# A change to a kernel

A Trainium2 kernel in raw Bass. Each change is traced through the code before it is run; then its result is given, and at the end why.

## The inputs

From the reference program:

~~~python
D_MODEL = 1024
BATCH = 1
SEQ = 256
DEPTH = 2
N_A = DEPTH // 2
N_B = DEPTH - N_A
HEAD_DIM = 64
MIX_WIDTH = D_MODEL
MEM_HEADS = 4
MEM_WIDTH = MEM_HEADS * HEAD_DIM
MEM_LEN = 256
CONV_CH = MIX_WIDTH - MEM_WIDTH
CONV_K = 3
NSA_HEADS = CONV_CH // HEAD_DIM
NSA_KV_GROUPS = 2
NSA_HPG = NSA_HEADS // NSA_KV_GROUPS
N_BRANCH = 3
NSA_Q_WIDTH = NSA_HEADS * HEAD_DIM
NSA_GATE_WIDTH = NSA_HEADS * N_BRANCH
CMP_LEN = 32
CMP_STRIDE = 16
CMP_HIDDEN = 256
SEL_BLOCK = 64
SEL_TOPK = 16
N_LOCAL_SEL = 2
WINDOW = 512
Q_BLOCK = 128
REL_BUCKETS = 32
REL_MAX_DIST = 1024
FF_DIM = 4 * D_MODEL
EPS = 1e-6
NEG = -1e30
FORCE_SCORE = 1e4
DEPTH_2 = 1
CHUNK = 64
NORM_EPS = 1e-6
RWKV_HEAD = 64
RWKV_WIDTH = D_MODEL
RWKV_HEADS = RWKV_WIDTH // RWKV_HEAD
DECAY_LORA = 64
AAA_LORA = 64
GATE_LORA = 128
RWKV_GN_EPS = 64e-5
RWKV_SPLITS = (RWKV_WIDTH, 2 * RWKV_WIDTH, 3 * RWKV_WIDTH, 3 * RWKV_WIDTH + DECAY_LORA, 3 * RWKV_WIDTH + DECAY_LORA + AAA_LORA)
SSD_WIDTH = 2 * D_MODEL
def setup_inputs(seed=0):
    out = dict(first_inputs(seed))
    for name, value in second_inputs(seed + 1).items():
        if name != "x":
            out[name + "_2"] = value
    return out
def setup_inputs(seed=0):
    import zlib
    import numpy as np
    out = dict(_drawn_inputs(seed))
    spreads = {}
    factors = {'b_q_gain': 5.214,
     'k_gain': 3.906,
     'mem_norm': 4.303,
     'mem_q_gain': 8.0,
     'mem_k_gain': 4.683,
     'b_gate_2': 3.558,
     'rwkv_w_decay_2': 4.713,
     'rwkv_k_k_2': 8.729,
     'rwkv_ln_g_2': 5.847,
     'rwkv_ln_b_2': 8.0,
     'ssd_norm_g_2': 3.428,
     'b_router_group_2': 38.469,
     'b_router_expert_2': 42.945,
     'cmp_pos': 2.811,
     'rwkv_r_k_2': 4.353,
     'ffn_norm_g_2': 4.361}
    for name, (base, spread) in spreads.items():
        noise = np.random.default_rng([zlib.crc32(name.encode()), seed]).standard_normal(out[name].shape)
        drawn = base * np.exp(spread * noise) if base else spread * noise
        out[name] = jnp.asarray(drawn.astype(out[name].dtype))
    for name, factor in factors.items():
        out[name] = (out[name] * factor).astype(out[name].dtype)
    return out
~~~

## The kernel

This version passes the check below. Parts that the changes do not touch are left out, as marked.

~~~python
from contextlib import ExitStack, contextmanager
import numpy as np
import concourse.bass as bass
from concourse import mybir
F32 = mybir.dt.float32
F32R = mybir.dt.float32r
BF16 = mybir.dt.bfloat16
I32 = mybir.dt.int32
ALU = mybir.AluOpType
ACT = mybir.ActivationFunctionType
AX = mybir.AxisListType
P = 128
S = 256
NT = S // P
D = 1024
KD = D // P
HD = 64
# ... lines 18 to 20 left out
NH = CONV_CH // HD
# ... lines 22 to 25 left out
M = 256
# ... lines 27 to 29 left out
NC = S // CMP_S - 1
# ... lines 31 to 33 left out
RC = RW // P
LORA = 64
CT = 64
CH = S // CT
# ... lines 38 to 45 left out
NE, NG, EPG, DE = 32, 4, 8, 512
RING = 4
SLOTS = 64
FAR = 1024.0
UC = 512
# ... lines 51 to 55 left out
def constants():
    i = np.arange(P)
    parts = {}
# ... lines 59 to 73 left out
    hot[np.where(y >= 0, bucket_of(y), NBK), np.arange(512)] = 1
    parts["hot"] = hot
    parts["headsel"] = np.arange(2)[None, :] == (i // HD)[:, None]
    parts["cmp_rows"] = (i[:, None] + P * np.arange(NT)[None, :]) >= CMP_L - 1
# ... lines 78 to 85 stand in the diff
        at[k] = (n, n + v.shape[1])
        n += v.shape[1]
    return np.concatenate([np.asarray(v, np.float32) for v in parts.values()], 1), at
class Chain:
    def __init__(self, eng, sem):
        self.eng, self.sem, self.n = eng, sem, 0
    def __call__(self, ins):
        self.n += 1
        ins.then_inc(self.sem, 1)
        self.eng.wait_ge(self.sem, self.n)
# ... lines 96 to 103 left out
        self.src = []
# ... lines 105 to 109 left out
        for n, src in enumerate(self.src):
# ... lines 111 to 114 left out
        _, kc, cols = self.src[n]
# ... lines 116 to 120 left out
        src, kc, cols = self.src[n]
        before = [u for u in range(n - RING, -1, -RING) if self.src[u] is not None][:1]
        if before and before[0] in self.done:
# ... lines 124 to 130 left out
def program(nc, a, out, at, dumps=()):
    with ExitStack() as ctx:
        seen = {}
        def sb(name, shape, dt=F32, on=None):
            seen[name] = seen.get(name, 0) + 1
            name = name if seen[name] == 1 else f"{name}_{seen[name]}"
            return (on or ctx).enter_context(nc.sbuf_tensor(name, shape, dt))
        used, cooling = [], []
        def sem(name):
            used.append(nc.alloc_semaphore(name=f"{name}_{len(seen)}_{len(used)}"))
            return used[-1]
# ... lines 142 to 150 left out
        def meeting():
            with nc.Block() as block:
                yield block
            end_stage()
        ps = ctx.enter_context(nc.psum_tensor("ps", [P, 8, 512], F32))
# ... lines 156 to 160 left out
        def c_(name):
            lo, hi = at[name]
            return const[:, lo:hi]
        ident = c_("ident")
# ... lines 165 to 170 left out
                    def _(sp):
                        sp.dma_start(dd, t[tuple(slice(None) for _ in t.shape)]).then_inc(ds, 16)
                        sp.wait_ge(ds, 16)
# ... lines 174 to 183 left out
        def columns(w, c0, c1, rows=D):
# ... lines 185 to 223 left out
        def stage(name, n_jobs, produce, consume, on_vector=lambda j: j % 2 == 0, uses=(), loads=()):
# ... lines 225 to 241 left out
                def _(dve):
                    chain = Chain(dve, chain_v)
                    for j in range(n_jobs):
                        if on_vector(j):
                            dve.wait_ge(full, j + 1)
                            consume(dve, j, bank(j), chain, True).then_inc(free_v, 1)
                @block.scalar
                def _(act):
                    chain = Chain(act, chain_a)
                    for j in range(n_jobs):
                        if not on_vector(j):
                            act.wait_ge(full, j + 1)
                            consume(act, j, bank(j), chain, False).then_inc(free_a, 1)
                @block.sync
                def _(sp):
                    for dst, src in loads:
                        sp.dma_start(dst, src).then_inc(loaded, 16)
                    if uses:
                        stream.prefetch(sp, max(dict(uses)) + 1)
                    if loads:
                        sp.wait_ge(loaded, 16 * len(loads))
        def split_stage(name, units, consume, src, pair=None, depth=3, on_vector=lambda j: j % 2 == 0, loads=(),
                        act_then=None, dve_then=None):
# ... lines 265 to 412 left out
        def feature_chunk(pe, u, c0, width, dst, src=None):
# ... lines 414 to 417 left out
        def token_tile(pe, u, c0, width, t, dst, src=None, first=True, last=True):
# ... lines 419 to 454 left out
        gains = sb("gains", [P, sum(n for _, _, n in gain_rows)])
        g_at, r = {}, 0
        for name, _, n in gain_rows:
            g_at[name] = (r, n)
            r += n
        def everywhere(v, n, off=0):
            return bass.AP(v.tensor, v.offset + off, [[0, P], [1, n]])
        def gain(name, i=0, n=HD):
            lo = g_at[name][0] + i
# ... lines 464 to 470 stand in the diff
        mem_v = sb("mem_v", [P, 2, M // P, MW], on=first)
# ... lines 472 to 476 left out
                def _(sp):
                    sp.wait_ge(x_landed, 16)
                    sp.wait_ge(bias_out, 16)
        def setup(mem, rows, table, hb):
            landed = sem("setup_landed")
            turned, taken, cleared = sem("setup_turned"), sem("setup_taken"), sem("setup_cleared")
            n = 0
            with meeting() as block:
                @block.gpsimd
                def _(pool):
                    pool.memset(rows[:, :, :], 0.0).then_inc(cleared, 1)
# ... lines 488 to 521 left out
                def _(pe):
                    pe.wait_ge(cleared, 2)
                    pe.wait_ge(landed, 16 * n)
                    pe.matmul(ps[0:NH, 3, :], table[0:NBK + 1, :], c_("hot")[0:NBK + 1, :],
                              start=True, stop=True).then_inc(turned, 1)
                    for i in range(3):
                        pe.transpose(ps[:, i, 0:P], rows[:, i, :], ident).then_inc(turned, 1)
# ... lines 529 to 537 left out
        def norm(name, src, outs, scaled=None, sync=None):
# ... lines 539 to 585 left out
                    def _(pe):
                        for t in range(NT):
                            pe.wait_ge(scale, 3 + t)
                            for c in range(KD):
                                mm = pe.transpose(ps[:, c, t * P:(t + 1) * P], scaled[:, t, c * P:(c + 1) * P], ident)
                                if t == NT - 1:
                                    mm.then_inc(turned, 1)
                    @block.sync
                    def _(sp):
                        if sync:
                            sync(sp)
# ... lines 597 to 600 left out
                def _(act):
                    for dst, src, sq, st, g, k in items:
                        act.activation(sq, src, ACT.Square).then_inc(sums, 1)
                    for n, (dst, src, sq, st, g, k) in enumerate(items):
                        act.wait_ge(means, 2 * n + 2)
                        act.activation(st[:, 1], st[:, 0], ACT.Sqrt).then_inc(roots, 1)
# ... lines 607 to 636 left out
                def produce(pe, j, bank):
                    layer, t = divmod(j, NT)
                    u = unit["mem_kv"] + layer
                    if t == 0:
                        stream.arrived(pe, u)
                    return token_tile(pe, u, 0, 2 * MW, t, bank, src=memT)
# ... lines 643 to 649 left out
                def turn(pe, j, bank):
                    layer, pair = divmod(j, MW // P)
                    for t in range(NT):
                        mm = pe.transpose(bank[:, t * P:(t + 1) * P], kn[:, layer, t, pair * P:(pair + 1) * P], ident)
                    return mm
# ... lines 655 to 854 left out
        def turn_into(name, src, chunks, dst, dst0=0, scale=None):
            def produce(pe, j, bank):
                for t in range(NT):
                    mm = pe.transpose(bank[:, t * P:(t + 1) * P], src[:, t, j * P:(j + 1) * P], ident)
                return mm
# ... lines 860 to 866 left out
        def turn_into_pair(name, src, chunks, pair, scale=None):
# ... lines 868 to 870 left out
                def _(pe):
                    for c in range(chunks):
                        if c >= 8:
                            pe.wait_ge(left, c - 7)
                        for t in range(NT):
                            mm = pe.transpose(ps[:, c % 8, t * P:(t + 1) * P], src[:, t, c * P:(c + 1) * P], ident)
                        mm.then_inc(turned, 1)
                @block.scalar
                def _(act):
                    for c in range(chunks):
                        act.wait_ge(turned, c + 1)
                        act.activation(pair[0][:, c, :], ps[:, c % 8, 0:S], ACT.Copy, scale=scale(c) if scale else 1.0)\
                            .then_inc(led, 1)
                @block.vector
                def _(dve):
                    for c in range(chunks):
                        dve.wait_ge(led, c + 1)
                        dve.scalar_tensor_tensor(pair[1][:, c, :], ps[:, c % 8, 0:S], scale(c) if scale else 1.0,
                                                 pair[0][:, c, :].bitcast(F32), ALU.mult, ALU.subtract)\
                            .then_inc(left, 1)
# ... lines 891 to 1145 left out
                def turn(pe, j, bank):
                    for k in range(2):
                        mm = pe.transpose(bank[:, k * P:k * P + G * NC], hidden[:, j, k * P:(k + 1) * P],
                                          ident[0:G * NC, 0:G * NC])
                    return mm
# ... lines 1151 to 1213 left out
                    def produce(pe, j, bank):
                        part, t = divmod(j, NT)
                        width = stream.src[u0 + part][2]
                        if t == 0:
                            stream.arrived(pe, u0 + part)
                        return token_tile(pe, u0 + part, 0, width, t, bank[:, 0:width])
# ... lines 1220 to 1327 left out
                    def _(act):
                        for n in range(CH):
                            act.wait_ge(turned, n + 1)
                            act.activation(pair[0][:, :, n * CT:(n + 1) * CT],
                                           ps[:, n].rearrange("p (c s) -> p c s", c=RC), ACT.Copy).then_inc(led, 1)
                    @block.vector
                    def _(dve):
                        for n in range(CH):
                            dve.wait_ge(led, n + 1)
                            part = slice(n * CT, (n + 1) * CT)
                            dve.tensor_tensor(pair[1][:, :, part], ps[:, n].rearrange("p (c s) -> p c s", c=RC),
                                              pair[0][:, :, part].bitcast(F32), ALU.subtract)
# ... lines 1340 to 1565 left out
                def _(pe):
                    for n, (g, p, s) in enumerate(order):
                        if s >= 0:
                            pe.wait_ge(taken, n - 1)
                            products(pe, g, p, s).then_inc(made, 1)
# ... lines 1571 to 1710 left out
        def ssd(u_out):
            HG = SH // SG
            GW = SW // SG
            with ExitStack() as on:
# ... lines 1715 to 1719 left out
                with ExitStack() as on2:
# ... lines 1721 to 1730 left out
                    def consume(eng, j, bank, chain, vector):
# ... lines 1732 to 1736 left out
                        for tap in (2, 1, 0):
                            back = 3 - tap
                            last = eng.scalar_tensor_tensor(d[:, back:], bank[:, 0:S - back],
# ... lines 1740 to 1815 left out
                with meeting() as block:
# ... lines 1817 to 1869 left out
                    def _(dve):
# ... lines 1871 to 1893 left out
                        def inputs(g):
                            if g >= 2:
                                dve.wait_ge(given, (g - 1) * HG)
                            for t in range(NT):
                                last = dve.tensor_tensor(per_head(xdt[:, g % 2, t, :]),
# ... lines 1899 to 1901 left out
                        def finish(g):
                            dve.wait_ge(given, (g + 1) * HG)
                            dve.wait_ge(z_opened, NT * (g + 1))
                            for t in range(NT):
# ... lines 1906 to 1909 left out
                                last = dve.tensor_tensor(u_out[:, t, cols_g], u_out[:, t, cols_g], xd[:, t, :], ALU.mult)
# ... lines 1911 to 1944 left out
        def project(name, u0, src, dst, parts=1, pair=None, depth=3, loads=()):
# ... lines 1946 to 1951 left out
        def merge(by_a, by_b, bias, gates):
            with ExitStack() as on:
# ... lines 1954 to 1963 left out
                split_stage("gate", token_products(ug, 4), lambda eng, j, bank, chain, vector:
                            eng.tensor_tensor(gate_of(j), bank, bias[:, cols_of(j)], ALU.add),
                            hT, on_vector=lambda j: True,
# ... lines 1967 to 1972 left out
        NR = NG + NE
        def router_inputs(on):
            wr = sb("w_router", [P, KD, NR], on=on)
            row = sb("r_gain", [P, D], on=on)
            landed = sem("router_landed")
            def load(sp):
                for lo, w in ((0, a["w_router_group_2"][0]), (NG, a["w_router_expert_2"][0])):
                    n = w.shape[1]
                    sp.dma_start(wr[:, :, lo:lo + n], w.rearrange("(k p) c -> p k c", p=P)).then_inc(landed, 16)
                sp.dma_start(row[:, :], everywhere(a["ffn_norm_g_2"], D)).then_inc(landed, 16)
# ... lines 1983 to 1989 stand in the diff
                t4 = sb("r_t4", [P, NT, NG], on=on)
# ... lines 1991 to 1996 left out
                dense = sb("r_dense", [P, NT, NG, EPG], on=on)
# ... lines 1998 to 2012 stand in the diff
                over = lambda v, shape: v.unsqueeze(2).broadcast_to(shape)
                with meeting() as block:
                    @block.scalar
                    def _(act):
                        act.wait_ge(asked, 1)
                        act.activation(t4[:, :, :], t4[:, :, :], ACT.Exp).then_inc(acted, 1)
                        act.wait_ge(asked, 2)
                        act.activation(pr[:, :, :], pr[:, :, :], ACT.Exp).then_inc(acted, 1)
                    @block.vector
                    def _(dve):
# ... lines 2023 to 2056 left out
                        chain(dve.tensor_tensor(one[:, 0], one[:, 0], over(s1[:, 5, :], shape8), ALU.mult))
                        for t in range(NT):
# ... lines 2059 to 2066 stand in the diff
                    def _(pe):
                        pe.matmul(ps[:, 0, 0:NE], before, flat(mask, 0), start=True, stop=True)
# ... lines 2069 to 2088 stand in the diff
                        dve.wait_ge(counted, 1)
                        r_ = rank[:, :, :].rearrange("p t e -> p (t e)")
                        m_ = mask[:, :].rearrange("p t g e -> p (t g e)")
                        d_ = dense[:, :].rearrange("p t g e -> p (t g e)")
# ... lines 2093 to 2096 left out
                        dve.tensor_scalar(r_, r_, FAR, None, ALU.add).then_inc(ranked, 1)
                        dve.tensor_tensor(l_, l_, d_, ALU.mult).then_inc(ranked, 1)
                        dve.wait_ge(ranked, 2)
# ... lines 2100 to 2121 stand in the diff
            landed_more = [on.enter_context(nc.semaphore(f"moe_landed_{s}")) for s in range(RING)]
            def load(sp):
                for s in range(RING):
# ... lines 2125 to 2131 stand in the diff
            trips = NE // body
            n_slots = 2 * RING
            per_trip = 3 * body // n_slots
            nm = DE // P
# ... lines 2136 to 2160 stand in the diff
                    return buf.rearrange("p (k c) -> p k c", k=4 if n % 3 == 2 else KD)
                def landed(n):
                    s = n % n_slots
                    return stream.sems[s] if s < RING else landed_more[s - RING]
# ... lines 2165 to 2169 left out
                with meeting() as block:
                    @block.tensor
                    def _(pe):
                        def gather(i, b):
                            pe.wait_ge(selected, i * body + (b + 1))
                            for c in range(KD):
# ... lines 2176 to 2192 stand in the diff
                            for k in range(KD):
                                for kind in range(2):
                                    mm = pe.matmul(ps[side(kind), 0, :], h_sel[:, k, :], w[kind][:, k, :],
                                                   start=(k == 0), stop=(k == KD - 1))
# ... lines 2197 to 2202 stand in the diff
                            if not last:
# ... lines 2204 to 2218 stand in the diff
                        for b in range(body):
                            expert(trips - 1, b, last=b == body - 1)
                        scatter(trips - 1, body)
                        close_sums(pe).then_inc(closed, 1)
                    @block.scalar
                    def _(act):
                        def expert(i, b):
                            act.wait_ge(grown, i * body + (b + 1))
                            act.activation(grown_sb[:, :], ps[:, 0], ACT.Copy).then_inc(grown_out, 1)
# ... lines 2228 to 2235 stand in the diff
                        for b in range(body):
                            expert(trips - 1, b)
                    @block.vector
# ... lines 2239 to 2272 stand in the diff
                        for b in range(body):
                            expert(trips - 1, b, last=b == body - 1)
                        dve.wait_ge(closed, 1)
# ... lines 2276 to 2279 left out
                    def _(sp):
                        stream.prefetch(sp, u0)
                        def load(n, i):
# ... lines 2283 to 2286 left out
                            b, kind = divmod(before, 3)
                            sp.wait_ge(lowered if kind == 2 else grown, j * body + (b + 1))
                            sp.dma_start(view(n), views[n % 3][i, n // 3]).then_inc(landed(n), 16)
                        def turn(i, last=False):
                            for b in range(body):
                                for n in range(n_slots + 3 * b, n_slots + 3 * b + 3):
                                    if n < 3 * body:
                                        load(n, i)
# ... lines 2295 to 2321 stand in the diff
            body = 4
            trips = NE // body
# ... lines 2324 to 2327 left out
            grown, opened, hid_ready, downs, weighed, rows_landed = \
                (sem("late_" + s) for s in ("grown", "opened", "hidden", "downs", "weighed", "rows_landed"))
            landed = [sem(f"late_landed_{s}") for s in range(RING)]
# ... lines 2331 to 2335 left out
            with ExitStack() as on:
                gates = sb("late_gates", [P, NE, S], on=on)
# ... lines 2338 to 2342 left out
                with meeting() as block:
# ... lines 2344 to 2385 left out
                    def _(dve):
                        with dve.If(any_late(dve)):
# ... lines 2388 to 2400 left out
                            dve.wait_ge(downs, body * trips + 1)
# ... lines 2402 to 2405 left out
                    def _(sp):
                        def load(n, i):
# ... lines 2408 to 2410 left out
                            else:
                                b, kind = divmod(m % (3 * body), 3)
                                j = i if m >= 0 else i - 1
                                if kind == 2:
                                    sp.wait_ge(downs, j * body + (b + 1))
                                else:
# ... lines 2417 to 2423 stand in the diff
                            with sp.Fori(0, trips - 1) as i:
# ... lines 2425 to 2430 left out
        def final_norm():
            with ExitStack() as on:
                row = sb("final_gain", [P, D], on=on)
# ... lines 2434 to 2436 left out
                landed, sums, scaled, rooted, done = (sem("final_" + s) for s in ("landed", "sums", "scaled", "rooted", "done"))
                stored = sem("stored")
                with meeting() as block:
                    @block.sync
                    def _(sp):
                        sp.dma_start(row[:, :], everywhere(a["final_norm_g_2"], D)).then_inc(landed, 16)
                        for t in range(NT):
                            sp.wait_ge(done, t + 1)
                            sp.dma_start(out[0, t * P:(t + 1) * P, :], y[:, t, :]).then_inc(stored, 16)
                        sp.wait_ge(stored, 16 * NT)
# ... lines 2447 to 2475 left out
                rows = sb("rows", [P, 3, P], on=on2)
# ... lines 2477 to 2510 left out
        with ExitStack() as on:
            flag = sb("late_flag", [1, 1], I32, on=on)
# ... lines 2513 to 2518 stand in the diff
                    wr, row, load_router, router_landed = router_inputs(on3)
                    def loads(sp):
                        load_router(sp)
# ... lines 2522 to 2529 stand in the diff
         "mem_norm mem_w_kv mem_q_gain mem_k_gain w_out mlp_norm w_up w_down attn_norm_g_2 w_in_2 b_gate_2 rwkv_mu_2 "
# ... lines 2531 to 2547 left out
~~~

## The check

Each version is built for the chip and then run in the instruction-level simulator with its race detector on. The run must end, and the outputs must be finite and agree with the reference within bounds. A version can fail by a data race, a semaphore race, a deadlock, NaN or inf, wrong values, a read of memory that it has not written, or a refusal by the build. The simulator fills memory that was never written with NaN and refuses most reads of bytes that still belong to an earlier tile.

## Change 1, to the kernel above

~~~diff
--- before.py
+++ after.py
@@ -78,8 +78,7 @@
     parts["desc4"] = np.broadcast_to(4.0 - np.arange(4), (P, 4))
     parts["desc8"] = np.broadcast_to(8.0 - np.arange(8), (P, 8))
     parts["ones"] = np.ones((P, P))
-    parts["slot_row"] = np.broadcast_to(np.arange(SLOTS), (P, SLOTS))
-    parts["slot_col"] = (i % SLOTS)[:, None]
+    parts["slot_row"] = np.broadcast_to(i % SLOTS, (P, P))
     parts["noughts"] = np.zeros((P, UC))
     at, n = {}, 0
     for k, v in parts.items():
@@ -464,7 +463,7 @@
             return gains[:, lo:lo + n]
         first = ctx.enter_context(ExitStack())
         acs_row = nc.dram_tensor("acs_row", [SH, S], F32, kind="Internal").ap()
-        gate_row = nc.dram_tensor("gate_row", [NE, 3, S], F32, kind="Internal").ap()
+        gate_row = nc.dram_tensor("gate_row", [NE, S], F32, kind="Internal").ap()
         dist_row = nc.dram_tensor("dist_row", [NH, 512], F32, kind="Internal").ap()
         cmp2 = sb("cmp_w2", [P, 2, 2, HD], on=first)
         mem_kT = sb("mem_kT", [P, 2, MW // P, M], on=first)
@@ -1983,7 +1982,7 @@
             def wait(sp):
                 sp.wait_ge(landed, 48)
             return wr, row, load, wait
-        def router(flag, scaled, h_tok, rank, wr, row):
+        def router(flag, scaled, h_tok, rank, wr, row, gate_parts, eye, stored):
             with ExitStack() as on:
                 lg = sb("router_logits", [P, NT, NR], on=on)
                 gsel = sb("r_gsel", [P, NT, NG], on=on)
@@ -1998,15 +1997,40 @@
                 mask = sb("r_mask", [P, NT, NG, EPG], on=on)
                 late = sb("r_late", [P, NT, NE], on=on)
                 late_any = sb("r_late_any", [P, 1], on=on)
-                rows = sb("r_rows", [NE, 3, S], on=on)
+                rows = sb("r_rows", [NE, S], on=on)
                 def produce(pe, j, bank):
                     for k in range(KD):
                         mm = pe.matmul(bank[:, 0:NR], hT[:, k, j * P:(j + 1) * P], wr[:, k, :], start=(k == 0),
                                        stop=(k == KD - 1))
                     return mm
-                stage("router", NT, produce, lambda eng, j, bank, chain, vector:
-                      eng.tensor_tensor(lg[:, j, :], bank[:, 0:NR], gains[:, g_at["b_rg"][0]:g_at["b_rg"][0] + NR],
-                                        ALU.add), on_vector=lambda j: True)
+                summed, made_h, cut = sem("router_summed"), sem("router_h"), sem("router_cut")
+                with meeting() as block:
+                    @block.tensor
+                    def _(pe):
+                        for t in range(NT):
+                            produce(pe, t, ps[:, t]).then_inc(summed, 1)
+                    @block.scalar
+                    def _(act):
+                        for t in range(NT):
+                            act.wait_ge(made_h, t + 1)
+                            act.activation(h_tok[0][:, t, :], scaled[:, t, :], ACT.Copy).then_inc(cut, 1)
+                        for t in range(NT):
+                            act.wait_ge(made_h, NT + t + 1)
+                            act.activation(h_tok[1][:, t, :], scaled[:, t, :], ACT.Copy).then_inc(cut, 1)
+                    @block.vector
+                    def _(dve):
+                        for t in range(NT):
+                            dve.tensor_tensor(scaled[:, t, :], scaled[:, t, :], row[:, :], ALU.mult).then_inc(made_h, 1)
+                        for t in range(NT):
+                            dve.wait_ge(cut, t + 1)
+                            dve.tensor_tensor(scaled[:, t, :], scaled[:, t, :], h_tok[0][:, t, :], ALU.subtract)\
+                                .then_inc(made_h, 1)
+                        for t in range(NT):
+                            dve.wait_ge(summed, t + 1)
+                            dve.tensor_tensor(lg[:, t, :], ps[:, t, 0:NR], gains[:, g_at["b_rg"][0]:g_at["b_rg"][0] + NR],
+                                              ALU.add)
+                            dve.wait_ge(cut, NT + t + 1)
+                            dve.tensor_tensor(h_tok[2][:, t, :], scaled[:, t, :], h_tok[1][:, t, :], ALU.subtract)
                 work, asked, acted = sem("r_work"), sem("r_asked"), sem("r_acted")
                 gl = lg[:, :, 0:NG]
                 shape4, shape8 = [P, NT, NG], [P, NT, EPG]
@@ -2059,8 +2083,8 @@
                             dve.tensor_tensor(dense[:, t], one[:, 0, t, :].unsqueeze(1).broadcast_to([P, NG, EPG]),
                                               gsel[:, t, :].unsqueeze(2).broadcast_to([P, NG, EPG]), ALU.mult)
                 flat = lambda v, t: v[:, t].rearrange("p g e -> p (g e)")
-                counted, ranked, turned, split, taken, stored, work2 = \
-                    (sem("r_" + n) for n in ("counted", "ranked", "turned", "split", "taken", "rows_stored", "work2"))
+                counted, ranked, turned, taken, work2 = \
+                    (sem("r_" + n) for n in ("counted", "ranked", "turned", "taken", "work2"))
                 before = c_("strict_incl")[:, 0:P]
                 with meeting() as block:
                     @block.tensor
@@ -2069,20 +2093,17 @@
                         pe.matmul(ps[:, 0, NE:2 * NE], c_("ones"), flat(mask, 0), start=True, stop=False)
                         pe.matmul(ps[:, 0, NE:2 * NE], before, flat(mask, 1), start=False, stop=True)\
                             .then_inc(counted, 1)
+                        for t in range(NT):
+                            for h in range(2):
+                                pe.matmul(ps[:, 4 + 2 * t + h], ident, x[:, t, h * UC:(h + 1) * UC], start=True,
+                                          stop=False)
                         pe.wait_ge(ranked, 3)
-                        for n, src in enumerate((rank[:, :, :], dense[:, :].rearrange("p t g e -> p t (g e)"), late[:, :, :])):
-                            for t in range(NT):
-                                mm = pe.transpose(ps[0:NE, 1 + n, t * P:(t + 1) * P], src[:, t], ident)
-                            mm.then_inc(turned, 1)
+                        for t in range(NT):
+                            mm = pe.transpose(ps[0:NE, 1, t * P:(t + 1) * P], late[:, t], ident)
+                        mm.then_inc(turned, 1)
                         pe.wait_ge(ranked, 4)
-                        pe.matmul(ps[0:1, 4, 0:1], c_("ones")[:, 0:1], late_any[:, :], start=True, stop=True)\
-                            .then_inc(turned, 1)
-                    @block.scalar
-                    def _(act):
-                        act.wait_ge(split, 1)
-                        act.activation(h_tok[0][:, :, :], scaled[:, :, :], ACT.Copy).then_inc(split, 1)
-                        act.wait_ge(split, 3)
-                        act.activation(h_tok[1][:, :, :], scaled[:, :, :], ACT.Copy).then_inc(split, 1)
+                        pe.matmul(ps[0:1, 0, 2 * NE:2 * NE + 1], c_("ones")[:, 0:1], late_any[:, :], start=True,
+                                  stop=True).then_inc(turned, 1)
                     @block.vector
                     def _(dve):
                         chain = Chain(dve, work2)
@@ -2100,22 +2121,21 @@
                         dve.tensor_reduce(late_any[:, :], l_, AX.X, ALU.max).then_inc(ranked, 1)
                         dve.wait_ge(ranked, 3)
                         dve.tensor_scalar(late_any[:, :], late_any[:, :], 0.0, None, ALU.is_gt).then_inc(ranked, 1)
-                        dve.tensor_tensor(scaled[:, :, :], scaled[:, :, :],
-                                          row[:, :].unsqueeze(1).broadcast_to([P, NT, D]), ALU.mult).then_inc(split, 1)
-                        for n in range(3):
-                            dve.wait_ge(turned, n + 1)
-                            dve.tensor_copy(rows[:, n, :], ps[0:NE, 1 + n, 0:S]).then_inc(taken, 1)
-                        dve.wait_ge(turned, 4)
-                        dve.tensor_copy(flag[:, :], ps[0:1, 4, 0:1])
-                        dve.wait_ge(split, 2)
-                        dve.tensor_tensor(scaled[:, :, :], scaled[:, :, :], h_tok[0][:, :, :], ALU.subtract)\
-                            .then_inc(split, 1)
-                        dve.wait_ge(split, 4)
-                        dve.tensor_tensor(h_tok[2][:, :, :], scaled[:, :, :], h_tok[1][:, :, :], ALU.subtract)
+                        g_ = gate_parts[:, :, :, :].rearrange("p t e i -> p (t e) i")
+                        for i in range(2):
+                            chain(dve.tensor_copy(g_[:, :, i], d_))
+                            chain(dve.tensor_tensor(d_, d_, g_[:, :, i], ALU.subtract))
+                        dve.tensor_copy(g_[:, :, 2], d_)
+                        for t in range(NT):
+                            dve.tensor_copy(eye[:, t, 0:P], ident)
+                        dve.wait_ge(turned, 1)
+                        dve.tensor_copy(rows[:, :], ps[0:NE, 1, 0:S]).then_inc(taken, 1)
+                        dve.wait_ge(turned, 2)
+                        dve.tensor_copy(flag[:, :], ps[0:1, 0, 2 * NE:2 * NE + 1])
                     @block.sync
                     def _(sp):
-                        sp.wait_ge(taken, 3)
-                        sp.dma_start(gate_row, rows[:, :, :]).then_inc(stored, 16)
+                        sp.wait_ge(taken, 1)
+                        sp.dma_start(gate_row, rows[:, :]).then_inc(stored, 16)
                         sp.wait_ge(stored, 16)
         def more_slots(on):
             more = sb("moe_slots", [P, RING, KD * UC], on=on)
@@ -2125,7 +2145,7 @@
                     src, kc, _ = stream.src[unit["moe"] + RING + s]
                     sp.dma_start(more[:, s, :].rearrange("p (k c) -> p k c", k=kc), src).then_inc(landed_more[s], 16)
             return more, landed_more, load
-        def experts_stage(h_tok, rank_col, more, landed_more):
+        def experts_stage(h_tok, rank_col, more, landed_more, gate_parts, eye):
             u0 = unit["moe"]
             assert u0 % RING == 0
             body = 8
@@ -2136,25 +2156,25 @@
             views = [a["w_exp_gate_2"][0].rearrange("(i b) (k p) c -> i b p k c", b=body, p=P),
                      a["w_exp_up_2"][0].rearrange("(i b) (k p) c -> i b p k c", b=body, p=P),
                      a["w_exp_down_2"][0].rearrange("(i b) (k p) c -> i b p k c", b=body, p=P)]
-            rows_v = gate_row.rearrange("(i b) r s -> i b (r s)", b=body)
             with ExitStack() as on:
                 h_sel = sb("moe_h", [P, KD, SLOTS], on=on)
                 grown_sb = sb("moe_grown", [P, DE], on=on)
                 opened_sb = sb("moe_silu", [P, nm, SLOTS], on=on)
                 hid_T = sb("moe_hidT", [P, nm, SLOTS], on=on)
-                y = sb("moe_y", [P, UC], on=on)
-                sel = sb("moe_sel", [P, NT, SLOTS], BF16, on=on)
-                spread = sb("moe_spread", [P, 2, S], on=on)
-                rows = sb("moe_rows", [P, 2, 2, S], on=on)
+                y_hi = sb("moe_y_hi", [P, UC], F32R, on=on)
+                y_lo = sb("moe_y_lo", [P, UC], F32R, on=on)
+                sel = sb("moe_sel", [P, NT, P], BF16, on=on)
+                spread = sb("moe_spread", [P, 2, S], F32R, on=on)
+                slot_gate = sb("moe_slot_gate", [P, 2, 1], on=on)
+                turned_sel = ps[:, 1, 0:NT * (P + 3)].rearrange("p (t n) -> p t n", t=NT)
                 acc = lambda t, h: ps[:, 4 + 2 * t + h]
                 side = lambda h: slice(h * SLOTS, (h + 1) * SLOTS)
                 turned_gate = ps[:, 1].rearrange("p (m c) -> p m c", m=nm)[:, :, 0:SLOTS]
                 turned_up = ps[:, 1].rearrange("p (m c) -> p m c", m=nm)[:, :, SLOTS:]
                 names = ("selected", "gathered", "h_in", "grown", "grown_out", "turned", "opened", "hid_ready",
-                         "lowered", "y_out", "spread_ready", "scattered", "closed")
-                (selected, gathered, h_in, grown, grown_out, turned, opened, hid_ready, lowered, y_out,
-                 spread_ready, scattered, closed) = (sem("moe_" + s) for s in names)
-                rows_in = [sem("moe_rows_in0"), sem("moe_rows_in1")]
+                         "lowered", "y_out", "y_rest", "spread_made", "spread_ready", "closed")
+                (selected, gathered, h_in, grown, grown_out, turned, opened, hid_ready, lowered, y_out, y_rest,
+                 spread_made, spread_ready, closed) = (sem("moe_" + s) for s in names)
                 def view(n):
                     s = n % n_slots
                     buf = slots[:, s, :] if s < RING else more[:, s - RING, :]
@@ -2176,17 +2196,23 @@
                                 for t in range(NT):
                                     for part in range(3):
                                         mm = pe.matmul(ps[:, 2, side(c)], h_tok[part][:, t, c * P:(c + 1) * P],
-                                                       sel[:, t, :], start=(t == 0 and part == 0),
+                                                       sel[:, t, 0:SLOTS], start=(t == 0 and part == 0),
                                                        stop=(t == NT - 1 and part == 2))
                             mm.then_inc(gathered, 1)
+                        def turn_selection():
+                            for t in range(NT):
+                                mm = pe.matmul(turned_sel[:, t, :], sel[:, t, :], eye[:, t, :], start=True, stop=True)
+                            mm.then_inc(spread_made, 1)
                         def scatter(i, n):
                             pe.wait_ge(y_out, i * body + (n + 1))
                             pe.wait_ge(spread_ready, i * body + (n + 1))
-                            for t in range(NT):
-                                for h in range(2):
-                                    mm = pe.matmul(acc(t, h), spread[side(h), (n + 1) % 2, t * P:(t + 1) * P],
-                                                   y[side(h), :], start=False, stop=False, skip_group_check=True)
-                            mm.then_inc(scattered, 1)
+                            for y, ready in ((y_hi, None), (y_lo, y_rest)):
+                                if ready:
+                                    pe.wait_ge(ready, i * body + (n + 1))
+                                for t in range(NT):
+                                    for h in range(2):
+                                        pe.matmul(acc(t, h), spread[side(h), (n + 1) % 2, t * P:(t + 1) * P],
+                                                  y[side(h), :], start=False, stop=False, skip_group_check=True)
                         def expert(i, b, last=False):
                             pe.wait_ge(h_in, i * body + (b + 1))
                             w = [arrived(pe, i, 3 * b), arrived(pe, i, 3 * b + 1)]
@@ -2197,6 +2223,7 @@
                             mm.then_inc(grown, 1)
                             scatter(i, b)
                             pe.wait_ge(grown_out, i * body + (b + 1))
+                            pe.wait_ge(spread_ready, i * body + (b + 2))
                             for m in range(nm):
                                 mm = pe.transpose(ps[:, 1, m * P:(m + 1) * P], grown_sb[:, m * P:(m + 1) * P], ident)
                             mm.then_inc(turned, 1)
@@ -2204,15 +2231,15 @@
                                 gather(i, b + 1)
                             w_down = arrived(pe, i, 3 * b + 2)
                             pe.wait_ge(hid_ready, i * body + (b + 1))
+                            if not last:
+                                turn_selection()
                             for f in range(nm):
                                 for h in range(2):
                                     mm = pe.matmul(ps[side(h), 3, :], hid_T[:, f, :], w_down[:, f, h * UC:(h + 1) * UC],
                                                    start=(f == 0), stop=(f == nm - 1))
                             mm.then_inc(lowered, 1)
-                        for t in range(NT):
-                            for h in range(2):
-                                pe.matmul(acc(t, h), ident, x[:, t, h * UC:(h + 1) * UC], start=True, stop=False)
                         gather(0, 0)
+                        turn_selection()
                         with pe.Fori(0, trips - 1) as i:
                             for b in range(body):
                                 expert(i, b)
@@ -2228,8 +2255,9 @@
                             act.wait_ge(turned, i * body + (b + 1))
                             act.activation(opened_sb[:, :, :], turned_gate, ACT.Silu).then_inc(opened, 1)
                             act.wait_ge(lowered, i * body + (b + 1))
-                            act.activation(y[:, :], ps[:, 3], ACT.Copy).then_inc(y_out, 1)
-                        act.activation(y[:, :], c_("noughts"), ACT.Copy).then_inc(y_out, 1)
+                            act.wait_ge(spread_ready, i * body + (b + 2))
+                            act.activation(y_hi[:, :], ps[:, 3], ACT.Copy, scale=slot_gate[:, b % 2, :]).then_inc(y_out, 1)
+                        act.activation(y_hi[:, :], c_("noughts"), ACT.Copy).then_inc(y_out, 1)
                         with act.Fori(0, trips - 1) as i:
                             for b in range(body):
                                 expert(i, b)
@@ -2239,34 +2267,40 @@
                     def _(dve):
                         def select(i, b):
                             if b:
-                                dve.wait_ge(gathered, i * body + b)
-                            ranks = rank_col[:, :, bass.ds(i * body + b, 1)]
+                                dve.wait_ge(spread_made, i * body + b)
+                            at_e = bass.ds(i * body + b, 1)
+                            ranks = rank_col[:, :, at_e]
+                            dve.tensor_copy(eye[:, :, P:], gate_parts[:, :, at_e, :].rearrange("p t e i -> p t (e i)"))
                             for t in range(NT):
-                                last = dve.tensor_scalar(sel[:, t, :], c_("slot_row")[:, 0:SLOTS], ranks[:, t, :], None,
+                                last = dve.tensor_scalar(sel[:, t, :], c_("slot_row"), ranks[:, t, :], None,
                                                          ALU.is_equal)
                             last.then_inc(selected, 1)
                         def spread_rows(i, b):
-                            dve.wait_ge(rows_in[b % 2], i * (16 * body // 2) + 16 * (b // 2 + 1))
-                            if b:
-                                dve.wait_ge(scattered, i * body + b)
-                            dve.scalar_tensor_tensor(spread[:, b % 2, :], rows[:, b % 2, 0, :], c_("slot_col"),
-                                                     rows[:, b % 2, 1, :], ALU.is_equal, ALU.mult)\
-                                .then_inc(spread_ready, 1)
+                            dve.wait_ge(spread_made, i * body + (b + 1))
+                            dve.tensor_reduce(slot_gate[:, b % 2, :], turned_sel[:, :, P:], AX.XY, ALU.add)
+                            dve.tensor_copy(spread[:, b % 2, :].rearrange("p (t n) -> p t n", t=NT),
+                                            turned_sel[:, :, 0:P]).then_inc(spread_ready, 1)
                         def tokens_in(i, b):
                             dve.wait_ge(gathered, i * body + (b + 1))
                             dve.tensor_copy(h_sel[:, :, :].rearrange("p k s -> p (k s)"), ps[:, 2]).then_inc(h_in, 1)
                         def expert(i, b, last=False):
                             if not last:
                                 select(i, b + 1)
-                            spread_rows(i, b)
                             dve.wait_ge(opened, i * body + (b + 1))
                             dve.tensor_tensor(hid_T[:, :, :], opened_sb[:, :, :], turned_up, ALU.mult)\
                                 .then_inc(hid_ready, 1)
                             if not last:
                                 tokens_in(i, b + 1)
-                        dve.memset(spread[:, 1, :], 0.0).then_inc(spread_ready, 1)
+                                spread_rows(i, b + 1)
+                            dve.wait_ge(lowered, i * body + (b + 1))
+                            dve.wait_ge(y_out, i * body + (b + 2))
+                            dve.scalar_tensor_tensor(y_lo[:, :], ps[:, 3], slot_gate[:, b % 2, :],
+                                                     y_hi[:, :].bitcast(F32), ALU.mult, ALU.subtract).then_inc(y_rest, 1)
+                        dve.tensor_copy(y_lo[:, :], c_("noughts")).then_inc(y_rest, 1)
+                        dve.tensor_copy(spread[:, 1, :], c_("noughts")[:, 0:S]).then_inc(spread_ready, 1)
                         select(0, 0)
                         tokens_in(0, 0)
+                        spread_rows(0, 0)
                         with dve.Fori(0, trips - 1) as i:
                             for b in range(body):
                                 expert(i, b)
@@ -2295,27 +2329,6 @@
                                     elif not last:
                                         load(n - 3 * body, i + 1)
                         with sp.Fori(0, trips - 1) as i:
-                            turn(i)
-                        turn(trips - 1, last=True)
-                    @block.gpsimd
-                    def _(pool):
-                        def load_rows(b, i):
-                            if b >= 2:
-                                pool.wait_ge(spread_ready, i * body + b)
-                            elif not isinstance(i, int) or i > 0:
-                                pool.wait_ge(spread_ready, (i - 1) * body + (b + body))
-                            pool.dma_start(rows[:, b % 2, :, :].rearrange("p r s -> p (r s)"),
-                                           rows_v[i, b][0:2 * S].unsqueeze(0).broadcast_to([P, 2 * S]))\
-                                .then_inc(rows_in[b % 2], 16)
-                        def turn(i, last=False):
-                            for b in range(body):
-                                if b + 2 < body:
-                                    load_rows(b + 2, i)
-                                elif not last:
-                                    load_rows(b + 2 - body, i + 1)
-                        load_rows(0, 0)
-                        load_rows(1, 0)
-                        with pool.Fori(0, trips - 1) as i:
                             turn(i)
                         turn(trips - 1, last=True)
         def late_experts(flag):
@@ -2417,7 +2430,7 @@
                                     sp.wait_ge(grown, j * (body * 2 * nb) + (b * 2 * nb + (kind + 1) * nb))
                             sp.dma_start(unit_view(n), views[n % 3][i, n // 3]).then_inc(landed[n % RING], 16)
                         with sp.If(any_late(sp)):
-                            sp.dma_start(gates[:, :, :], bass.AP(gate_row.tensor, 2 * S, [[0, P], [3 * S, NE], [1, S]]))\
+                            sp.dma_start(gates[:, :, :], bass.AP(gate_row.tensor, 0, [[0, P], [S, NE], [1, S]]))\
                                 .then_inc(rows_landed, 16)
                             for n in range(RING):
                                 load(n, 0)
@@ -2513,6 +2526,8 @@
             with ExitStack() as on2:
                 more, landed_more, load_more = more_slots(on2)
                 rank = sb("rank", [P, NT, NE], on=on2)
+                gate_parts = sb("gate_parts", [P, NT, NE, 3], BF16, on=on2)
+                eye = sb("eye", [P, NT, P + 3], BF16, on=on2)
                 h_tok = [sb("h_tok_" + part, [P, NT, D], BF16, on=on2) for part in ("hi", "mid", "lo")]
                 with ExitStack() as on3:
                     scaled = sb("n5_scaled", [P, NT, D], on=on3)
@@ -2522,8 +2537,8 @@
                         load_more(sp)
                         router_landed(sp)
                     norm("n5", x, [("ffn_norm", 0, hT)], scaled, sync=loads)
-                    router(flag, scaled, h_tok, rank, wr, row)
-                experts_stage(h_tok, rank, more, landed_more)
+                    router(flag, scaled, h_tok, rank, wr, row, gate_parts, eye, sem("rows_stored"))
+                experts_stage(h_tok, rank, more, landed_more, gate_parts, eye)
             late_experts(flag)
         final_norm()
 NAMES = ("x mem mix_norm a_w_in a_conv_w b_w_in b_q_gain kv_norm w_kv_shared k_gain cmp_pos cmp_w1 cmp_w2 rel_bias "
~~~

### Trace

1. Hunks in order.
 - Constants: `slot_row` becomes [128, 128] of `i % SLOTS`, and `slot_col` goes.
 - `gate_row` shrinks to [NE, S].
 - Router: a logits meeting with `summed`, `made_h`, `cut` on banks 0 and 1; `h_tok` is made there; `rows` becomes [NE, S].
 - Second router meeting: x goes into banks 4..7, one transpose pair into bank 1, the flag into bank 0 column 64, and `gate_parts` and `eye` are filled.
 - Experts: `y_hi`, `y_lo`, wide `sel`, F32R `spread`, `slot_gate`, `turned_sel` in bank 1, semaphores `y_rest` and `spread_made`; the gpsimd row loads go.
 - Late experts: new `gate_row` strides. Caller: two buffers and `sem("rows_stored")`.

2. Constants. `np.broadcast_to(i % SLOTS, (P, P))` lays 0..63, 0..63 along the free dimension. `sel[token, s]` is one where rank equals s % 64, so a selection holds two copies. The gather takes `sel[:, t, 0:SLOTS]`, the first copy. The printed reader of `slot_col` is removed.

3. Logits meeting. VectorE raises `made_h` to 1 and 2 by the products. ScalarE waits 1 and 2, writes `h_tok[0]` and raises `cut` to 1 and 2. Does the subtract overwrite `scaled[:, t]` while ScalarE reads it? `dve.wait_ge(cut, t + 1)` closes that, and orders the subtract behind its own earlier product too, since ScalarE waited for that product. The subtracts give `made_h` 3 and 4; ScalarE waits for them and gives `cut` 3 and 4; `h_tok[2]` waits 3 and 4. The products no longer follow the routing, but logits use `hT`, and `row` arrives through `router_landed(sp)` in the norm.

4. Logit banks: t=0 uses bank 0 and t=1 bank 1; each read waits `summed` t+1. While VectorE reads bank 0, TensorE may write bank 1, a different bank.

5. Second meeting. Banks 4..7 get `start=True, stop=False` from x. The old flag matmul used bank 4 and would have cleared that bank's bits; the new one is in bank 0, column 64, so the open sums survive. Bank 0 is still read for ranks before then, but the flag matmul waits `ranked` 4, and that VectorE increment follows the rank work. The late transposes wait 3, after the mask product (`ranked` 2). `turned` 1 covers bank 1 and 2 covers the flag; the two waits match. One `taken` precedes the store.

6. Splitting `dense`: is it changed while needed? `late` used it before `ranked` 2, and VectorE waited for 2. PE no longer transposes it. Each copy and subtract is wrapped in `chain`, so every same-engine dependence has a wait. Three bf16 parts carry the fp32 gate. `g_` is [P, 64, 3] against `d_` [P, 64]. `eye[:, t, 0:P]` is written here and columns P.. by `select`.

7. Late rows: tensor [NE, S], read with strides [S, NE] and [1, S] from offset 0. That agrees.

8. Selection turn. `sel.T @ eye` gives [128 slots, 131] per t. Two take 262 fp32 columns of bank 1, below 512. The second `start=True` clears bits but not data, and neither group accumulates later.

9. Counts, first trip. `spread_ready` is 1 from the noughts copy and 2 from `spread_rows(0, 0)`, whose `spread_made` wait is 1. Expert 0: `select(0, 1)` waits `spread_made` 1, so `sel` and `eye` are free. PE scatters expert -1 with `y_out`, `y_rest`, `spread_ready` at 1, from slot 1, all zeros. Then `spread_ready` 2 is required before the grown transposes enter bank 1. `turn_selection` for expert 1 follows `hid_ready` 1, after both ScalarE and VectorE have read bank 1. VectorE then reads it at `spread_made` 2.

10. Middle trip, i=1, b=3. VectorE writes spread slot 0 for expert 12 at `spread_made` 13. Slot 0 held expert 10, read by scatter 11 in PE's expert 11, earlier in PE order than that turn. Matmuls complete in program order, so this closes. The trip edge gives `spread_rows(i, 8)` slot 0, the parity of the next expert 0.

11. Last trip. Expert 31 makes no turn, selection or spread. Its transposes need `spread_ready` 3*8+9 = 33, and 1+32 increments give 33. The final scatter needs 33 of `y_out`, `y_rest` and `spread_ready`, each 1+32, and reads slot (8+1)%2 = 1, that of expert 31.

12. Do bank 3 and the y buffers collide? ScalarE reads bank 3 after `lowered`; VectorE reads it only after `y_out` b+2. PE refills it in the next expert after `scatter`, which waits for both `y_out` and `y_rest`. `y_hi` is overwritten only after the next `lowered`, behind PE's wait on `y_rest`. `slot_gate[:, b % 2]` is ready for ScalarE through `spread_ready` b+2; the other slot's last ScalarE reader was awaited through `y_out`.

13. Can the engines wait in a circle? In expert b PE needs last expert's `y_rest`, then `spread_ready`, both already issued by VectorE. VectorE needs `opened`, `gathered`, `spread_made`, `lowered`, in PE's issue order. No circle appears.

14. Operands. `scale=slot_gate[:, b % 2, :]` is [P, 1] fp32. GpSimd touches no PSUM. `scalar_tensor_tensor` has one PSUM tensor, `ps[:, 3]`, and one SBUF tensor. F32R pairs are written by ScalarE and VectorE, rounded high part and remainder; spread values 0 and 1 are exact. `eye` rows start on 2-byte multiples, legal for bf16.

15. Space per partition in the experts: constants +252, `gate_parts` 384, `eye` 524, `y` +2048, `sel` +256, `slot_gate` 8, rows -4096: a net fall of 624 bytes. The router's rows fall by 2048 against 1160 gained.

16. `sem("rows_stored")` is now created before the router's first meeting and used in its third. Would `end_stage()` recycle it in between, so that a later name shares it? The body of `end_stage` and the handling of `cooling` are left out, so the risk stays open and no fault is shown. `close_sums` is also left out.

17. Weighing: the riskiest new access is the sharing of bank 1 by `turned_sel` and the grown transposes, closed by `pe.wait_ge(spread_ready, i * body + (b + 2))` and by `hid_ready`. No printed line yields a failure; the remaining doubt is the lifetime of `rows_stored`. The forecast is that the version passes.

Verdict before the run: it passes the check (chance of passing: 73 in 100).

### Result

The version passed the check. It also gave the right result on a Trainium2 chip.

## Why change 1 passed

A near version failed with a data race:

~~~text
PsumBankConflict: PSUM bank conflict (core 0): PE WRITE(ps) and the earlier DVE READ(ps) both use PSUM bank 1, partitions 0-31, and nothing orders them: the earlier instruction is DVE instruction #1148 and engine PE is only synchronized with DVE instructions through #1146.
Prior Instruction I-12820 : DVE TensorCopy out=[dt.float32r@moe_spread_set:[[512, 128], [1, 256]]] in=[dt.float32@ps_set+512:[[4096, 128], [131, 2], [1, 128]]]  update:S[moe_spread_ready_189_12]++1
[cut]
~~~

From that version to this one:

~~~diff
--- before.py
+++ after.py
@@ -2224,4 +2224,5 @@
                             scatter(i, b)
                             pe.wait_ge(grown_out, i * body + (b + 1))
+                            pe.wait_ge(spread_ready, i * body + (b + 2))
                             for m in range(nm):
                                 mm = pe.transpose(ps[:, 1, m * P:(m + 1) * P], grown_sb[:, m * P:(m + 1) * P], ident)
~~~

Bank 1 carries two things: the selection turned into `turned_sel`, which VectorE reads in `spread_rows`, and the `grown_sb` transposes that TensorE writes in `expert`. VectorE issues `tokens_in(i, b + 1)` before `spread_rows(i, b + 1)`. TensorE's wait on `h_in` in the next expert therefore covers only the first. Its scatter waits for `spread_ready` at `i * body + (b + 1)`, which is the previous spread; its wait on `y_rest` covers the current spread from expert 1 on, but in expert 0 it is met by the noughts copy, which VectorE issues before `spread_rows(0, 0)`. The added `pe.wait_ge(spread_ready, i * body + (b + 2))` covers the current one. Before expert 0 the noughts copy gives 1 and `spread_rows(0, 0)` gives 2, the value required.

Without that line the checker named a DVE TensorCopy from `ps_set+512`, pattern `[131, 2], [1, 128]`, into `moe_spread_set`. That is the copy of `turned_sel[:, :, 0:P]`. TensorE was synchronized only through #1146, while the copy is #1148. #1146 is likely the `tokens_in` copy and the PE write likely the first grown transpose, since the message is cut before that instruction. The reverse order is held by `hid_ready`, awaited before `turn_selection()`.

The deciding rule is in the message and the PSUM skill page: two engines' accesses to one bank and quadrant must be ordered.

The trace in hindsight. The forecast was right. Steps 9 and 17 decided it: they take `spread_ready` 2 as the value required before the grown transposes enter bank 1, exactly the wait that the near version lacks. Two details are false, and neither changes the forecast. Step 6 says that each copy and subtract is wrapped in `chain`, but `dve.tensor_copy(g_[:, :, 2], d_)` and the `eye` copies are not; the conclusion stands, since the subtract that the last `gate_parts` copy depends on is chained. Steps 1 and 5 call the meeting that opens banks 4..7 the second, but it is the router's third, as step 16 counts. The recounts hold: 262 columns in bank 1, 33 for `spread_ready` at the end, a net fall of 624 bytes. Step 16 rested on the left-out body of `end_stage`; the pass settles for this version that `rows_stored` caused no failure. Step 5 rested partly on the left-out body of `close_sums`, as step 16 notes, and the right values settle that the sums opened from x survive to the end.

To carry over. When a change puts a second product into a PSUM bank that already cycles between TensorE and VectorE, check that TensorE's wait before each rewrite counts the last VectorE read of that bank, not an earlier VectorE instruction such as the one behind `h_in`.
